# A change to a kernel

A Trainium2 kernel in raw Bass. Each change is traced through the code before it is run; then its result is given, and at the end why.

## The inputs

From the reference program:

~~~python
D_MODEL = 1024
BATCH = 1
SEQ = 256
DEPTH = 2
GRID_W = 64
CTX_LEN = 256
N_MIXERS = 2
N_RET_LAYERS = (DEPTH + 1) // 2
N_DIFF_LAYERS = DEPTH // 2
RET_HEADS = 4
RET_DK = D_MODEL // RET_HEADS
RET_DV = 2 * RET_DK
RET_CHUNK = 128
RET_IN = 2 * RET_HEADS * RET_DK + 3 * RET_HEADS * RET_DV
DIFF_HEADS = 8
DIFF_D = D_MODEL // (2 * DIFF_HEADS)
DIFF_Q_BLOCK = 128
FFN_HIDDEN = ((8 * D_MODEL // 3 + 127) // 128) * 128
CONV_W = 3
ROPE_BASE = 10000.0
EPS = 1e-6
DEPTH_2 = 1
HEAD_DIM = 64
N_HEADS_A = 8
N_HEADS_B = 8
D_A = N_HEADS_A * HEAD_DIM
D_B = N_HEADS_B * HEAD_DIM
N_IDX_HEADS = 8
IDX_DIM = 64
D_RNN = 512
N_RNN_BLOCKS = 8
RNN_BLOCK = D_RNN // N_RNN_BLOCKS
CONV_WIDTH = 4
LRU_C = 8.0
D_FF = 4 * D_MODEL
MOBA_BLOCK = 256
MOBA_TOPK = 3
DSA_MAX_TOPK = 256
Q_BLOCK = 128
N_BUCKETS = 32
MAX_DISTANCE = 128
N_BRANCHES = 3
N_ATTN_HEADS = N_HEADS_A + N_HEADS_B
NEG = -1e30
D_IN = sum(IN_SPLITS)
IN_OFFSETS = tuple(int(o) for o in np.cumsum(IN_SPLITS)[:-1])
def setup_inputs(seed=0):
    out = dict(first_inputs(seed))
    for name, value in second_inputs(seed + 1).items():
        if name != "x":
            out[name + "_2"] = value
    return out
def setup_inputs(seed=0):
    import zlib
    import numpy as np
    out = dict(_drawn_inputs(seed))
    spreads = {}
    factors = {'diff_lq1': 2.963,
     'diff_lk1': 4.29,
     'diff_lq2': 2.922,
     'diff_lk2': 3.953,
     'ffn_conv_b': 5.168,
     'b_r_2': 8.0,
     'b_i_2': 4.522}
    for name, (base, spread) in spreads.items():
        noise = np.random.default_rng([zlib.crc32(name.encode()), seed]).standard_normal(out[name].shape)
        drawn = base * np.exp(spread * noise) if base else spread * noise
        out[name] = __import__('jax').numpy.asarray(drawn.astype(out[name].dtype))
    for name, factor in factors.items():
        out[name] = (out[name] * factor).astype(out[name].dtype)
    return out
~~~

## The kernel

This version passes the check below. Parts that the changes do not touch are left out, as marked.

~~~python
import math
from contextlib import ExitStack
import numpy as np
import concourse.bass as bass
from concourse import mybir
ALU = mybir.AluOpType
ACT = mybir.ActivationFunctionType
AX = mybir.AxisListType
F32 = mybir.dt.float32
F32R = mybir.dt.float32r
BF16 = mybir.dt.bfloat16
P = 128
D = 1024
KD = D // P
SEQ, CTX = 256, 256
TOK = SEQ + CTX
# ... lines 17 to 20 left out
FT = FH // P
# ... lines 22 to 28 left out
UNIT = 1024
SLOTS = 4
# ... lines 31 to 40 left out
    half = width // 2
# ... lines 42 to 95 left out
    for k, q0, w, _ in blocks:
# ... lines 97 to 103 left out
MIXG0, MLPG0, CW0, CB0, BR0, BI0, LAM0, SUB0 = 64, 72, 80, 96, 100, 104, 108, 112
class Track:
    def __init__(self, eng):
        self.eng, self.n, self.i, self.per, self.start, self.last = eng, {}, None, {}, {}, None
# ... lines 108 to 110 left out
    def mark(self, ins, sem):
        ins.then_inc(sem, 1)
        self.n[sem.name] = self.n.get(sem.name, 0) + 1
        self.last = sem
    def settle(self):
        if self.last is not None:
            self.eng.wait_ge(self.last, self.value(self.last))
# ... lines 118 to 127 left out
        self.base, self.i, self.per, self.start = 0, None, 0, 0
    def now(self):
        return self.base if self.i is None else self.base + self.i * self.per
    def next(self):
        v = self.now()
        self.base += 1
        return v
# ... lines 135 to 142 left out
def build(nc, a, out):
    ctx = ExitStack()
    with ctx:
        def sb(name, shape, dt=F32):
            return ctx.enter_context(nc.sbuf_tensor(name, shape, dt))
        def sem(name):
            return ctx.enter_context(nc.semaphore(name))
# ... lines 150 to 152 left out
        wh = sb("wh", [P, SLOTS, UNIT], F32R)
        wl = sb("wl", [P, SLOTS, UNIT], F32R)
        uh = sb("uh", [P, KD, TOK], F32R)
        ul = sb("ul", [P, KD, TOK], F32R)
# ... lines 157 to 160 left out
        res = sb("res", [P, 4, D])
        junk = sb("junk", [P, D], BF16)
        ident = sb("ident", [P, P])
# ... lines 164 to 166 left out
        gcol = sb("gcol", [P, 113])
# ... lines 168 to 171 left out
        acol = sb("acol", [P, 2, 8])
        st = sb("st", [P, 80])
# ... lines 174 to 176 left out
        epsc = sb("epsc", [P, 1])
# ... lines 178 to 180 left out
        ps = ctx.enter_context(nc.psum_tensor("ps", [P, 8, 512], F32))
# ... lines 182 to 205 left out
        xn = area(8, 4, D)
        ptmp = area(0, 4, 512)
        gb = area(44, 2, D)
        gn = area(52, D)
        ytmp = area(60, 2, D)
        aring = area(71, 2, UNIT)
        rows_a, xt = [area(8 + 4 * t, D) for t in range(4)], area(24, KD, TOK)
        first = [area(kb, UNIT) for kb in (0, 4, 40, 44, 54, 58, 71, 75)]
# ... lines 214 to 223 left out
        ah8, al8 = (v[:, :, :].rearrange("p j (k n) -> p (j k) n", k=2) for v in (ah, al))
# ... lines 225 to 260 left out
        def mcols(k, c0, n):
            return mcol[:, layer[0], k, c0:c0 + n]
        layer = [0]
        main, side = 0, 4
# ... lines 265 to 282 stand in the diff
        def turned_bank(i, h):
# ... lines 284 to 289 left out
        def tiles_of(nt, part):
            return range(part * nt // 2, (part + 1) * nt // 2)
# ... lines 292 to 298 left out
        unit_used = sem("unit_used")
        turned = sem("turned")
        act_evac = sem("act_evac")
        emptied = sem("emptied")
        act_own = sem("act_own")
        vec_own = sem("vec_own")
# ... lines 305 to 324 left out
        rows_done = sem("rows_done")
        h_ready = sem("h_ready")
        rms_done = sem("rms_done")
        rstd_ready = sem("rstd_ready")
# ... lines 329 to 334 stand in the diff
        z_abs, lg_exp, lg_ready = sem("z_abs"), sem("lg_exp"), sem("lg_ready")
# ... lines 336 to 377 left out
        def _(sp):
# ... lines 379 to 494 left out
        def _(pe):
            S, G, A = Count(), Count(), Count()
            def open_group():
                half = 4 * (G.base % 2)
                g = G.next()
                if not (isinstance(g, int) and g < 2):
                    pe.wait_ge(emptied, g - 1)
                return half
            def three(o, lh, ll, rh, rl, first, last):
                pe.matmul(o, lh, rh, start=first, stop=False)
                pe.matmul(o, lh, rl, start=False, stop=False)
                return pe.matmul(o, ll, rh, start=False, stop=last)
# ... lines 507 to 547 left out
            def step_down(bank0, tiles, first, last, late=True, kt=None, half=False, src=None, finish=False, apart=False):
# ... lines 549 to 552 left out
                for p, some in enumerate(passes):
# ... lines 554 to 556 left out
                    for j in range(SLOTS):
# ... lines 558 to 570 left out
                        if p == len(passes) - 1:
                            mm.then_inc(unit_used, 1)
                        elif j == SLOTS - 1:
                            mm.then_inc(rows_done, 1)
            def finish_apart(bank0, tiles):
                for c in range(2):
                    for j in range(SLOTS):
                        for t in tiles:
                            mm = three(ps[:, bank0(t) + c, :], ah[:, j, t * P:(t + 1) * P], al[:, j, t * P:(t + 1) * P],
                                       wh[:, j, c * 512:c * 512 + 512], wl[:, j, c * 512:c * 512 + 512], False, j == SLOTS - 1)
# ... lines 581 to 587 stand in the diff
                pe.transpose(ps[:, side, 0:n], rows[0:n, batch, :], ident[0:n, 0:n]).then_inc(turned, 1)
            row_groups = Count()
            def begin_row():
                G.next()
# ... lines 592 to 623 stand in the diff
            def all_emptied():
                pe.wait_ge(emptied, G.now())
# ... lines 626 to 645 left out
            def turn_table():
# ... lines 647 to 649 left out
                pe.matmul(ps[0:16, side, 0:384], tab, hot, start=True, stop=True).then_inc(turned, 1)
# ... lines 651 to 1007 left out
            def project_qk(i):
# ... lines 1009 to 1018 left out
                for x, tiles in enumerate(passes):
                    for j in range(SLOTS):
# ... lines 1021 to 1030 left out
                        if x == len(passes) - 1:
                            mm.then_inc(unit_used, 1)
                        yield SLOTS * x + j
            def project_v(i):
# ... lines 1035 to 1039 left out
                for j in units():
# ... lines 1041 to 1047 left out
                    mm.then_inc(unit_used, 1)
                    yield j
                values_group[0] = g + 1
            def attend_early(p, j):
# ... lines 1052 to 1057 left out
                    if p:
                        turn_dy(p - 1)
# ... lines 1060 to 1065 stand in the diff
                pe.wait_ge(dpt_ready, DH - 2)
                for s in range(2):
                    base = S.next() * SLOTS
# ... lines 1069 to 1074 stand in the diff
                                pe.wait_ge(dyt_lo, LAST + 1 + k % 2 if apart else k // 2 + 1)
                                for t in z:
# ... lines 1077 to 1079 left out
                                if 1 in z:
                                    mm.then_inc(unit_used, 1)
                                elif j == 3:
                                    mm.then_inc(rows_done, 1)
# ... lines 1084 to 1102 left out
            for k in project_heads():
# ... lines 1104 to 1112 left out
                elif k == 4:
                    values(LAST, range(1, 2))
# ... lines 1115 to 1121 stand in the diff
                step_features(SEQ, fresh=True)
                step_features(SEQ)
# ... lines 1124 to 1131 stand in the diff
                pe.wait_ge(emptied, g - 1)
                for j in units(fresh):
# ... lines 1134 to 1144 left out
                    mm.then_inc(unit_used, 1)
                    yield j, 4 - half
            def other_emptied():
                pe.wait_ge(emptied, G.now() - 1)
# ... lines 1149 to 1280 left out
            for _ in mix_step("t"):
# ... lines 1282 to 1290 stand in the diff
                            mm = three(ps[:, half + 2 * t + c, :], lh8[:, kt + j, t * P:(t + 1) * P], ll8[:, kt + j, t * P:(t + 1) * P],
                                       wh[:, j, c * 512:(c + 1) * 512], wl[:, j, c * 512:(c + 1) * 512],
                                       first and j == 0, last and j == SLOTS - 1)
                        if t:
                            mm.then_inc(unit_used, 1)
# ... lines 1296 to 1301 stand in the diff
                    mm = pe.transpose(ps[:, half + 2 * t + f // 4, (f % 4) * P:(f % 4 + 1) * P],
                                      mg[:, 2 * t + f // 4, (f % 4) * P:(f % 4 + 1) * P], ident[:, :])
                mm.then_inc(mg_turned, 1)
            for kt in (0, 4):
                pe.wait_ge(yab_lo, 2 + kt // 2)
# ... lines 1307 to 1310 left out
            ctx_h, ctx_l = uh[:, :, SEQ:TOK], ul[:, :, SEQ:TOK]
# ... lines 1312 to 1319 left out
            for t, j in rows_by_tile(half, ctx_h, ctx_l, 0, True, False, wo_rows):
                if (t, j) == (0, 0):
# ... lines 1322 to 1330 stand in the diff
                step_features(SEQ, fresh=True)
# ... lines 1332 to 1336 left out
        def _(act):
            T = Track(act)
            W, S, Q = Count(), Count(), Count()
# ... lines 1340 to 1342 left out
            def split(size=UNIT, late=None, n=0, units=range(SLOTS)):
                s = W.next() if units[-1] == SLOTS - 1 else W.now()
                if late:
                    A.next()
                for j in units:
                    act.wait_ge(raw_loaded[j], s * 32 + 32)
                    if not (isinstance(s, int) and s == 0):
                        act.wait_ge(unit_used, s * SLOTS + (j - SLOTS + 1))
                    T.mark(act.activation(wh[:, j, 0:size], raw[:, j, 0:size], ACT.Copy), hi_done)
                    if late:
                        T.mark(act.activation(ah[:, j, 0:n], late(j), ACT.Copy), ak_hi)
            def step_full():
# ... lines 1355 to 1357 left out
                act.wait_ge(unit_used, S.next() * SLOTS + SLOTS)
                return half
            def group_full():
                half = 4 * (par.base % 2)
                par.next()
                T.settle()
                act.wait_ge(turned, Q.next() + 1)
                return half
# ... lines 1366 to 1373 left out
            def row_square(src, t, square, root, done):
                T.settle()
                T.mark(act.activation(junk[:, :], src, ACT.Square, scale=float(D) ** -0.5,
                                      accum_out=st[:, square + t:square + t + 1]), act_own)
# ... lines 1378 to 1389 left out
            def split_rows(part, s, units):
                W.next() if units[-1] == SLOTS - 1 else None
                step = S_RETO + RH * part + s
                for j in units:
                    act.wait_ge(raw_loaded[j], step * 32 + 32)
                    act.wait_ge(unit_used, step * SLOTS + (j - SLOTS + 1))
# ... lines 1396 to 1401 left out
            def rms(tiles, src, width, cols, waits=None):
                for t in tiles:
                    if waits:
                        waits(t)
                    if T.last is not None:
                        T.settle()
                    T.mark(act.activation(junk[:, 0:width], src(t), ACT.Square, scale=float(width) ** -0.5,
                                          accum_out=st[:, cols[0] + t:cols[0] + t + 1]), act_own)
                T.settle()
# ... lines 1411 to 1437 stand in the diff
                T.settle()
# ... lines 1439 to 1442 left out
            halves = [0]
            def shift(k, f):
                return 0.0 if shift0[0] is None else mcols(k, shift0[0] + f, 1)
# ... lines 1446 to 1598 left out
            act.wait_ge(acol_ready, norms[0])
# ... lines 1600 to 1607 left out
            def project(source, n, after):
                act.wait_ge(emptied, after)
                T.settle()
                split(512, lambda j: source(4 + j // 2), n)
                with act.Fori(0, 4) as i:
                    W.enter(i, 1)
                    A.enter(i, 1)
                    T.enter(i, {hi_done: 4, ak_hi: 4})
                    split(UNIT, lambda j: source(i * 4 + (6 + j)), n)
                W.leave(4)
                A.leave(4)
                T.leave(4)
                S.base += 6
            def rows_full(part):
                if part == 0:
                    projections[0] += 1
# ... lines 1624 to 1642 stand in the diff
                p = par.base % 2
                hb = step_full()
                for m in range(2):
                    T.mark(act.activation(lin[:, p, m, 0:n], ps[:, hb + 2 + m, 0:n], ACT.Identity,
                                          scale=conv_col(n, ft + (FT + m)), bias=conv_col(n, ft + (3 * FT + m))),
# ... lines 1648 to 1650 left out
            first = par.now()
            for i in range(11):
                if i == 0:
                    act.wait_ge(unit_used, S_UP0 * SLOTS)
# ... lines 1655 to 1742 left out
            def take_dy(i, heads=range(2)):
# ... lines 1744 to 1746 left out
                T.mark(act.activation(ah8[:, k:k + n, :], ps[:, heads_v + turned_bank(i, heads[0]), o:o + n * SEQ].rearrange("p (h n) -> p h n", h=n), ACT.Copy,
                                      scale=lamt[:, 5:6]), dyt_hi)
# ... lines 1749 to 1790 left out
                root_values(range(h, h + 1))
# ... lines 1792 to 1800 stand in the diff
                    c.enter(i, n)
                T.enter(i, {hi_done: 8, act_evac: 2, act_own: 2, ffn_lin: 2})
# ... lines 1803 to 1810 left out
            start_late(lambda j: hid2[:, j, :], SEQ, first + 2)
            split(units=range(3, 4))
# ... lines 1813 to 1821 stand in the diff
            def read_values(dst):
                hb = step_full()
                T.mark(act.activation(dst, ps[:, hb, :], ACT.Copy), act_evac)
# ... lines 1825 to 1829 left out
            def softmax(n, wide):
# ... lines 1831 to 1833 left out
                for x in range(4) if wide else range(4, 8):
                    c0, w = (x * SEQ, SEQ) if x < 4 else (1024 + (x - 4) * P, P)
                    T.mark(act.activation(e[:, c0:c0 + w], e[:, c0:c0 + w], ACT.Exp, bias=st[:, c + x:c + 1 + x],
                                          accum_out=st[:, c + 8 + x:c + 9 + x]), exp_done if x == 7 else act_own)
# ... lines 1838 to 1965 left out
            split()
# ... lines 1967 to 1978 stand in the diff
                T.mark(act.activation(hid3[:, ds(k, 4), :], ps[:, hb:hb + 4, 0:SEQ], ACT.Relu), act_evac)
            first = par.now()
# ... lines 1981 to 1992 left out
            act.wait_ge(emptied, par.now())
# ... lines 1994 to 2003 left out
            rows_full(0)
            wait_residual(0)
            T.mark(rms((0,), lambda t: res[:, t, :], D, (0, 4)), rms_done)
# ... lines 2007 to 2013 stand in the diff
                if c == 0:
                    T.mark(act.activation(st[:, 3:4], st[:, 1:2], ACT.Identity, bias=epsc[:, 0:1]), act_own)
            T.mark(act.activation(st[:, 5:6], st[:, 2:3], ACT.Sqrt, bias=st[:, 3:4]), rms_done)
        @block.vector
        def _(vec):
            T = Track(vec)
            W, S, Q, par, E = Count(), Count(), Count(), Count(), Count()
            norms = [0]
            def split(size=UNIT, late=None, n=0, units=range(SLOTS)):
                s = W.next() if units[-1] == SLOTS - 1 else W.now()
                x = A.next() if late else None
                for j in units:
                    vec.wait_ge(hi_done, s * SLOTS + (j + 1))
                    T.mark(vec.tensor_tensor(wl[:, j, 0:size], raw[:, j, 0:size], wh[:, j, 0:size], ALU.subtract), lo_done)
                    if late:
                        vec.wait_ge(ak_hi, x * SLOTS + (j + 1))
                        T.mark(vec.tensor_tensor(al[:, j, 0:n], late(j), ah[:, j, 0:n], ALU.subtract), ak_lo)
            def step_full():
# ... lines 2032 to 2034 left out
                vec.wait_ge(unit_used, S.next() * SLOTS + SLOTS)
                return half
            def group_full():
                half = 4 * (par.base % 2)
                par.next()
                T.settle()
                vec.wait_ge(turned, Q.next() + 1)
                return half
            def tick(sem):
                T.settle()
                T.mark(vec.memset(spare[:, :], 0.0), sem)
            def act_read():
                vec.wait_ge(act_evac, E.next() + 1)
# ... lines 2048 to 2050 left out
            def take_cols(dst, n):
                group_full()
                src = ps[:, side, 0:n]
                if len(dst.shape) == 3:
                    src = src.rearrange("p (a b) -> p a b", a=dst.shape[1])
# ... lines 2056 to 2091 left out
            def own(ins):
                T.mark(ins, vec_own)
                T.settle()
            def scales(gain0, scale0):
                T.settle()
                for k in range(2):
                    T.mark(vec.scalar_tensor_tensor(out=acol[:, k, :], in0=mcols(k, scale0, 8), scalar=1.0,
                                                    in1=gcol[:, gain0:gain0 + 8], op0=ALU.add, op1=ALU.mult), (vec_own, acol_ready)[k])
            def apply_odd(p, j, hb, x, k, shift0):
                if j == 0:
                    vec.wait_ge(part_turned, p + 1)
                f = 2 * j + 1
                T.mark(vec.tensor_scalar(x[:, f, :], normed_out(hb, f), acol[:, k, f:f + 1], mcols(k, shift0 + f, 1),
                                         ALU.mult, ALU.add), part_odd)
# ... lines 2106 to 2118 left out
            def split_rows(part, s, units):
                a = A.next() if units[-1] == SLOTS - 1 else A.now()
                w = W.next() if units[-1] == SLOTS - 1 else W.now()
                for j in units:
                    vec.wait_ge(hi_done, w * SLOTS + j + 1)
                    T.mark(vec.tensor_tensor(wl[:, j, :], raw[:, j, :], wh[:, j, :], ALU.subtract), lo_done)
# ... lines 2125 to 2167 stand in the diff
            def log_sigmoid():
# ... lines 2169 to 2377 left out
            def project(source, n, nt, gate_dmas):
                T.settle()
                split(512, lambda j: source(4 + j // 2), n)
                with vec.Fori(0, 3) as i:
                    W.enter(i, 1)
                    A.enter(i, 1)
                    T.enter(i, {lo_done: 4, ak_lo: 4})
                    split(UNIT, lambda j: source(i * 4 + (6 + j)), n)
                W.leave(3)
                A.leave(3)
                T.leave(3)
                take_gates(nt, gate_dmas)
                split(UNIT, lambda j: source(18 + j), n)
                S.base += 6
            def take_gates(nt, dmas):
# ... lines 2393 to 2395 left out
                gates[0] += 16 * dmas
# ... lines 2397 to 2417 stand in the diff
                seqs = n // SEQ
# ... lines 2419 to 2612 left out
            for h in range(2):
# ... lines 2614 to 2621 stand in the diff
                T.enter(i, {lo_done: 8, emptied: 2, vec_own: 6, ffn_conv: 2})
# ... lines 2623 to 2630 left out
            start_late(lambda j: hid2[:, j, :], SEQ)
# ... lines 2632 to 2639 stand in the diff
                close()
# ... lines 2641 to 2876 left out
            parts(3)
# ... lines 2878 to 2903 stand in the diff
                act_read()
# ... lines 2905 to 2926 left out
            T.leave(7)
# ... lines 2928 to 2937 stand in the diff
            def by_root(t, parts):
                vec.wait_ge(rms_done, rms_parts[0] + 1 + t)
# ... lines 2940 to 2955 stand in the diff
                r = 0
                for v in parts:
                    n = int(np.prod(v.shape)) // P
                    src = bass.AP(v.tensor, v.offset, [[P, n], [1, P]])
                    pool.dma_start(rows[r:r + n, batch, :], src).then_inc(rows_loaded[batch], 16)
                    r += n
            def load_residual():
                pool.dma_start(res[:, 0:2, :], a["x"][0].rearrange("(t p) n -> p t n", p=P)).then_inc(x_loaded, 16)
                pool.dma_start(res[:, 2:4, :], a["ctx"][0].rearrange("(t p) n -> p t n", p=P)).then_inc(ctx_loaded, 16)
            pool.memset(c32[:, :, :], 0.0).then_inc(cvec_zero, 1)
            pool.dma_start(ident[:, :], a["k_ident"]).then_inc(ident_loaded, 16)
            pool.dma_start(picks[:, :], a["k_pick"]).then_inc(pick_loaded, 16)
            pool.wait_ge(cvec_zero, 1)
            pool.memset(epsc[:, :], EPS).then_inc(eps_set, 1)
# ... lines 2970 to 2980 left out
            def load_gates(l, conds, part, gain):
                for c in range(conds):
                    pool.dma_start(gb[:, c, :], mods[l, c, part * D:(part + 1) * D].unsqueeze(0).to_broadcast([P, D])).then_inc(gate_loaded, 16)
# ... lines 2984 to 3054 left out
~~~

## The check

Each version is built for the chip and then run in the instruction-level simulator with its race detector on. The run must end, and the outputs must be finite and agree with the reference within bounds. A version can fail by a data race, a semaphore race, a deadlock, NaN or inf, wrong values, a read of memory that it has not written, or a refusal by the build. The simulator fills memory that was never written with NaN and refuses most reads of bytes that still belong to an earlier tile.

## Change 1, to the kernel above

~~~diff
--- before.py
+++ after.py
@@ -265,18 +265,11 @@
         def normed_out(hb, f):
             c = (f // 2 % 2) * SEQ
             return ps[:, hb + 2 * (f % 2) + f // 4, c:c + SEQ]
-        def parts_of(u, nt, half):
-            if nt == 4:
-                return u[:, half * 4:half * 4 + 4, :], ptmp
-            return (u[:, half * 4:half * 4 + 4, 0:SEQ],
-                    ptmp.rearrange("p b (c n) -> p (b c) n", c=2)[:, half * 4:half * 4 + 4, :])
-        def blocks_of(nt, half, mine):
-            if nt == 4:
-                return [(b, c, half * 4 + b, c) for b in (2 * mine, 2 * mine + 1) for c in range(2)]
-            return [(mine, c, half * 4 + 2 * mine + c, 0) for c in range(2)]
-        def normed_block(nt, half, b, c):
-            x = parts_of(uh, nt, half)[1]
-            return x[:, b, c * 256:(c + 1) * 256] if nt == 4 else x[:, 2 * b + c, :]
+        def pair_of(u, q):
+            return u[:, 2 * q:2 * q + 2, 0:SEQ]
+        normed = ptmp.rearrange("p b (c n) -> p (b c) n", c=2)
+        def turned_tile(half, f, c0, c1):
+            return ps[:, half + f % 2, (f % 4) // 2 * 256 + c0:(f % 4) // 2 * 256 + c1]
         def score_bank(i, h, t):
             return 0 if (h, t) == ((1, 1) if i == LAST else (1, 0)) else 2
         LAST = DH // 2 - 1
@@ -329,6 +322,7 @@
         xn_vec = sem("xn_vec")
         acol_ready = sem("acol_ready")
         u_half = sem("u_half")
+        half_done, y_squared = sem("half_done"), sem("y_squared")
         u_high = sem("u_high")
         u_low = sem("u_low")
         gate_loaded = sem("gate_loaded")
@@ -581,7 +575,7 @@
                         if c:
                             mm.then_inc(unit_used, 1)
                         elif j == SLOTS - 1:
-                            mm.then_inc(rows_done, 1)
+                            mm.then_inc(half_done, 1)
             def turn_rows(batch, n, loads):
                 pe.wait_ge(rows_loaded[batch], 16 * loads)
                 begin_row()
@@ -592,32 +586,26 @@
                 if row_groups.next():
                     pe.wait_ge(emptied, row_groups.now() - 1)
             turned_norms = [0]
-            def turn_normed(nt):
+            def turn_normed(first, second):
                 halves = [open_group()]
                 turned_norms[0] += 1
-                def turn(hb, half, part):
-                    for b in range(4):
-                        for t in tiles_of(nt, part):
-                            f = half * 4 + b
-                            o = ps[:, hb + b, t * P:(t + 1) * P] if nt == 4 else \
-                                ps[:, hb + b // 2, (b % 2) * 256 + t * P:(b % 2) * 256 + (t + 1) * P]
-                            mm = pe.transpose(o, xn[:, t, f * P:(f + 1) * P], ident[:, :])
-                    return mm
-                for part in range(2):
-                    for t in tiles_of(nt, part):
-                        vec_turned[0] += 1
-                        pe.wait_ge(xn_vec, vec_turned[0])
-                    for half in range(2):
-                        if half and not part:
-                            if turned_norms[0] > 0:
-                                keep_clock(ps[:, halves[0] + 3, 384:TOK], 12)
-                            halves.append(open_group())
-                        mm = turn(halves[half], half, part)
-                        if part:
-                            mm.then_inc(turned, 1)
-                    if not part and turned_norms[0] > 0:
-                        keep_clock(ps[:, halves[0] + 3, 384:TOK], 6)
-            vec_turned = [0]
+                def turn(half, t, f):
+                    return pe.transpose(turned_tile(halves[half], f, t * P, (t + 1) * P), xn[:, t, f * P:(f + 1) * P], ident[:, :])
+                n = 3 * turned_norms[0] - 2
+                pe.wait_ge(xn_vec, n)
+                for f in range(4):
+                    turn(0, 0, f)
+                keep_clock(ps[:, halves[0] + 3, 384:TOK], first)
+                halves.append(open_group())
+                for f in range(4, KD):
+                    turn(1, 0, f)
+                keep_clock(ps[:, halves[0] + 3, 384:TOK], second)
+                for f in range(KD):
+                    if f % 4 == 0:
+                        pe.wait_ge(xn_vec, n + 1 + f // 4)
+                    mm = turn(f // 4, 1, f)
+                    if f % 2:
+                        mm.then_inc(turned, 1)
             def keep_clock(o, n):
                 for _ in range(n):
                     pe.matmul(o, ident[:, :], ident[:, :], start=True, stop=True)
@@ -1060,6 +1048,16 @@
                 elif j == 2:
                     score(p, 1, 0)
                     score(p, 1, 1)
+            def heads_apart(units):
+                for c in range(2):
+                    for j in units:
+                        k = SLOTS + j
+                        mm = three(ps[:, heads_q + 2 + c, :], ah8[:, k, P:2 * P], al8[:, k, P:2 * P],
+                                   wh[:, j, c * 512:(c + 1) * 512], wl[:, j, c * 512:(c + 1) * 512], k == 0, k == KD - 1)
+                        if c:
+                            mm.then_inc(unit_used, 1)
+                        elif j == units[-1]:
+                            mm.then_inc(half_done, 1)
             def project_heads():
                 G.next()
                 pe.wait_ge(dqkt_ready, DH // 2)
@@ -1069,6 +1067,9 @@
                     for half in (range(0, 2), range(2, 4)):
                         apart = s == 1 and half[0] == 2
                         for z in ((0,), (1,)) if apart else ((0, 1),):
+                            if z == (1,):
+                                heads_apart(half)
+                                continue
                             for j in half:
                                 pe.wait_ge(lo_done, base + j + 1)
                                 k = 4 * s + j
@@ -1115,7 +1116,7 @@
                     turn_dy(LAST, range(0, 1))
                 elif k == 5:
                     turn_dy(LAST, range(1, 2))
-            turn_normed(2)
+            turn_normed(10, 4)
             with pe.Fori(0, 5) as i:
                 S.enter(i, 2)
                 G.enter(i, 2)
@@ -1124,8 +1125,8 @@
             S.leave(5)
             G.leave(5)
             step_features(SEQ)
-            project(2, 6, half=True)
-            turn_normed(2)
+            project(2, 6, half=True, apart=True)
+            turn_normed(10, 4)
             def mix_step(kind, n=512, fresh=False):
                 g = G.next()
                 half = 4 * (g % 2)
@@ -1282,9 +1283,12 @@
                 pass
             for _ in mix_step("t"):
                 pass
-            def rows_by_tile(half, lh8, ll8, kt, first, last, done):
+            def rows_by_tile(half, lh8, ll8, kt, first, last, done, apart=False):
                 base = S.next() * SLOTS
                 for t in range(2):
+                    if t and apart:
+                        tile_apart(half, lh8, ll8, kt)
+                        continue
                     for j in range(SLOTS):
                         pe.wait_ge(lo_done, base + j + 1)
                         for c in range(2):
@@ -1296,6 +1300,15 @@
                         elif j == SLOTS - 1:
                             mm.then_inc(done, 1)
                         yield t, j
+            def tile_apart(half, lh8, ll8, kt):
+                for c in range(2):
+                    for j in range(SLOTS):
+                        mm = three(ps[:, half + 2 + c, :], lh8[:, kt + j, P:2 * P], ll8[:, kt + j, P:2 * P],
+                                   wh[:, j, c * 512:(c + 1) * 512], wl[:, j, c * 512:(c + 1) * 512], False, j == SLOTS - 1)
+                        if c:
+                            mm.then_inc(unit_used, 1)
+                        elif j == SLOTS - 1:
+                            mm.then_inc(half_done, 1)
             def turn_merged(t, half):
                 pe.wait_ge(merged, t + 1)
                 for f in range(KD):
@@ -1322,9 +1335,9 @@
                     turn_merged(1, 4 - half)
                 elif (t, j) == (0, 3):
                     pe.wait_ge(mg_lo, 2)
-            for _ in rows_by_tile(half, ctx_h, ctx_l, 4, False, True, rows_done):
+            for _ in rows_by_tile(half, ctx_h, ctx_l, 4, False, True, rows_done, apart=True):
                 pass
-            turn_normed(2)
+            turn_normed(8, 3)
             with pe.Fori(0, 4) as i:
                 S.enter(i, 2)
                 G.enter(i, 2)
@@ -1411,27 +1424,49 @@
                 n = len(tiles)
                 return act.activation(st[:, cols[1] + tiles[0]:cols[1] + tiles[0] + n],
                                       st[:, cols[0] + tiles[0]:cols[0] + tiles[0] + n], ACT.Sqrt, bias=epsc[:, 0:1])
-            def norm_rows(nt, part):
-                tiles = tiles_of(nt, part)
+            def square_half(src, c, done):
+                T.settle()
+                T.mark(act.activation(junk[:, 0:512], src, ACT.Square, scale=float(D) ** -0.5,
+                                      accum_out=st[:, 1 + c:2 + c]), done)
+                T.settle()
+                if c == 0:
+                    T.mark(act.activation(st[:, 3:4], st[:, 1:2], ACT.Identity, bias=epsc[:, 0:1]), act_own)
+            def root_halves(done):
+                T.settle()
+                T.mark(act.activation(st[:, 5:6], st[:, 2:3], ACT.Sqrt, bias=st[:, 3:4]), done)
+            def norm_first():
                 rms_parts[0] += 1
                 if rms_parts[0] > 1:
                     act.wait_ge(rstd_ready, rms_parts[0] - 1)
-                T.mark(rms(tiles, lambda t: res[:, t, :], D, (0, 4)), rms_done)
+                T.mark(rms((0,), lambda t: res[:, t, :], D, (0, 4)), rms_done)
+            def norm_second():
+                rms_parts[0] += 1
+                for c in range(2):
+                    wait_residual(1 + c)
+                    if c == 0:
+                        act.wait_ge(rstd_ready, rms_parts[0] - 1)
+                    square_half(res[:, 1, c * 512:c * 512 + 512], c, act_own)
+                    if c == 0:
+                        yield
+                root_halves(rms_done)
             rms_parts = [0]
-            def prep(nt):
+            def prep():
                 norms[0] += 1
                 act.wait_ge(acol_ready, norms[0])
-                for half in range(2):
-                    hb = group_full()
-                    for b, c, f, k in blocks_of(nt, half, 0):
-                        T.mark(act.activation(normed_block(nt, half, b, c), ps[:, hb + b, c * 256:(c + 1) * 256],
-                                              ACT.Identity, scale=acol[:, k, f:f + 1], bias=shift(k, f)), act_own)
+                for q in range(SLOTS):
+                    if q % 2 == 0:
+                        hb = group_full()
+                    else:
+                        act.wait_ge(turned, Q.next() + 1)
+                    f = 2 * q
+                    T.mark(act.activation(normed[:, f, :], turned_tile(hb, f, 0, SEQ), ACT.Identity,
+                                          scale=acol[:, 0, f:f + 1], bias=shift(0, f)), act_own)
+                    halves[0] += 1
                     T.settle()
-                    u, x = parts_of(uh, nt, half)
-                    T.mark(act.activation(u[:, 0:2, :], x[:, 0:2, :], ACT.Copy), u_high)
-                    halves[0] += 1
                     act.wait_ge(u_half, halves[0])
-                    T.mark(act.activation(u[:, 2:4, :], x[:, 2:4, :], ACT.Copy), act_evac)
+                    T.mark(act.activation(pair_of(uh, q), pair_of(normed, q), ACT.Copy), u_high)
+                    if q < 2:
+                        split(units=range(2 + q, 3 + q))
             def start_late(src, n, done):
                 if done:
                     act.wait_ge(emptied, done)
@@ -1624,19 +1659,27 @@
                     act.wait_ge(rows_done, projections[0] + 1)
                 else:
                     act.wait_ge(unit_used, S.now() * SLOTS)
-            def finish_rows(nt):
-                halves = [4 * ((par.base + z) % 2) for z in range(nt // 2)]
-                par.base += nt // 2
-                bank = lambda t: halves[t // 2] + 2 * (t % 2)
-                for part in range(2):
-                    rows_full(part)
-                    T.mark(rms(tiles_of(nt, part), lambda t: ps[:, bank(t):bank(t) + 2, :], D, (0, 4)), act_evac)
-                    split(units=range(part, part + 1))
-                    wait_residual(part)
-                    norm_rows(nt, part)
-                split(units=range(2, SLOTS))
+            def finish_rows():
+                hb = 4 * (par.next() % 2)
+                rows_full(0)
+                T.settle()
+                T.mark(act.activation(junk[:, :], ps[:, hb:hb + 2, :], ACT.Square, scale=float(D) ** -0.5,
+                                      accum_out=st[:, 0:1]), y_squared)
+                T.settle()
+                T.mark(act.activation(st[:, 4:5], st[:, 0:1], ACT.Sqrt, bias=epsc[:, 0:1]), act_evac)
+                split(units=range(0, 1))
+                act.wait_ge(half_done, projections[0])
+                square_half(ps[:, hb + 2, :], 0, y_squared)
+                wait_residual(0)
+                norm_first()
+                rows_full(1)
+                square_half(ps[:, hb + 3, :], 1, y_squared)
+                root_halves(act_evac)
+                split(units=range(1, 2))
+                for _ in norm_second():
+                    pass
             def wait_residual(part):
-                act.wait_ge(h_ready, 2 * projections[0] - 1 + part)
+                act.wait_ge(h_ready, 3 * projections[0] - 2 + part)
             projections = [0]
             F = Count()
             def read_ffn(ft, n):
@@ -1792,9 +1835,9 @@
             for h in range(2):
                 take_dy(LAST, range(h, h + 1))
             S.base += 2
-            finish_rows(2)
+            finish_rows()
             shift0[0] = 24
-            prep(2)
+            prep()
             first = par.now()
             with act.Fori(0, 5) as i:
                 for c, n in ((W, 2), (S, 2), (par, 2), (F, 2)):
@@ -1813,9 +1856,9 @@
             read_ffn(20, SEQ)
             project(lambda k: hid2[:, k, :], SEQ, par.now())
             roots_next()
-            finish_rows(2)
+            finish_rows()
             shift0[0] = None
-            prep(2)
+            prep()
             def read_half(dst):
                 hb = step_full()
                 T.mark(act.activation(dst[:, 0:2, :], ps[:, hb:hb + 2, 0:SEQ], ACT.Copy), act_evac)
@@ -1967,12 +2010,13 @@
             S.base += 2
             par.next()
             roots_next()
-            for part in range(2):
-                rows_full(part)
-                wait_residual(part)
-                norm_rows(2, part)
-                split(units=range(2 * part, 2 * part + 2))
-            prep(2)
+            rows_full(0)
+            wait_residual(0)
+            norm_first()
+            split(units=range(0, 1))
+            for _ in norm_second():
+                split(units=range(1, 2))
+            prep()
             def read_hidden(k):
                 split()
                 hb = step_full()
@@ -2007,7 +2051,7 @@
             wait_residual(1)
             for c in range(2):
                 if c:
-                    act.wait_ge(h_ready, 2 * projections[0] + 1)
+                    wait_residual(2)
                 T.mark(act.activation(junk[:, 0:512], res[:, 1, c * 512:c * 512 + 512], ACT.Square, scale=float(D) ** -0.5,
                                       accum_out=st[:, 1 + c:2 + c]), act_own)
                 T.settle()
@@ -2125,43 +2169,48 @@
                     vec.wait_ge(ak_hi, a * SLOTS + j + 1)
                     o = part * SEQ
                     T.mark(vec.tensor_tensor(al[:, j, o:o + SEQ], yt[:, 4 * s + j, o:o + SEQ], ah[:, j, o:o + SEQ], ALU.subtract), ak_lo)
-            def norm_rows(nt, part, early=()):
-                tiles = tiles_of(nt, part)
+            def norm_rows(t, parts):
                 rms_parts[0] += 1
-                if early:
-                    split(units=early)
                 vec.wait_ge(rms_done, rms_parts[0])
-                T.mark(vec.reciprocal(st[:, 8 + tiles[0]:9 + tiles[-1]], st[:, 4 + tiles[0]:5 + tiles[-1]]), rstd_ready)
-                T.settle()
-                for t in tiles:
-                    T.mark(vec.tensor_scalar(xn[:, t, :], res[:, t, :], st[:, 8 + t:9 + t], None, ALU.mult), xn_vec)
+                T.mark(vec.reciprocal(st[:, 8 + t:9 + t], st[:, 4 + t:5 + t]), rstd_ready)
+                T.settle()
+                for o in parts:
+                    T.mark(vec.tensor_scalar(xn[:, t, o], res[:, t, o], st[:, 8 + t:9 + t], None, ALU.mult), xn_vec)
             rms_parts, highs = [0], [0]
-            def prep(nt, gain0, scale0):
-                for k in range(nt // 2):
-                    if scale0 is None:
-                        ins = vec.tensor_copy(acol[:, k, :], gcol[:, gain0:gain0 + 8])
-                    else:
-                        ins = vec.scalar_tensor_tensor(out=acol[:, k, :], in0=mcols(k, scale0, 8), scalar=1.0,
-                                                       in1=gcol[:, gain0:gain0 + 8], op0=ALU.add, op1=ALU.mult)
-                    T.mark(ins, acol_ready if k == nt // 2 - 1 else vec_own)
-                for half in range(2):
-                    if half:
-                        split(units=range(2, 3))
-                    hb = group_full()
-                    mine = blocks_of(nt, half, 1)
-                    for b, c, f, k in mine:
-                        T.mark(vec.tensor_scalar(normed_block(nt, half, b, c), ps[:, hb + b, c * 256:(c + 1) * 256],
-                                                 acol[:, k, f:f + 1],
-                                                 mcols(k, scale0 - 8 + f, 1) if scale0 is not None else 0.0,
-                                                 ALU.mult, ALU.add), u_half if (b, c, f, k) == mine[-1] else vec_own)
-                    u, x = parts_of(uh, nt, half)
-                    low = parts_of(ul, nt, half)[0]
+            whole, parted = (slice(0, D),), (slice(0, 512), slice(512, D))
+            def scales(gain0, scale0):
+                if scale0 is None:
+                    ins = vec.tensor_copy(acol[:, 0, :], gcol[:, gain0:gain0 + 8])
+                else:
+                    ins = vec.scalar_tensor_tensor(out=acol[:, 0, :], in0=mcols(0, scale0, 8), scalar=1.0,
+                                                   in1=gcol[:, gain0:gain0 + 8], op0=ALU.add, op1=ALU.mult)
+                T.mark(ins, acol_ready)
+            def prep(scale0):
+                def apply_odd(q, hb):
+                    f = 2 * q + 1
+                    T.mark(vec.tensor_scalar(normed[:, f, :], turned_tile(hb, f, 0, SEQ), acol[:, 0, f:f + 1],
+                                             mcols(0, scale0 - 8 + f, 1) if scale0 is not None else 0.0, ALU.mult, ALU.add), u_half)
+                def low(q):
                     highs[0] += 1
+                    T.settle()
                     vec.wait_ge(u_high, highs[0])
-                    T.mark(vec.tensor_tensor(low[:, 0:2, :], x[:, 0:2, :], u[:, 0:2, :], ALU.subtract), u_low)
-                    tick(emptied)
-                    act_read()
-                    T.mark(vec.tensor_tensor(low[:, 2:4, :], x[:, 2:4, :], u[:, 2:4, :], ALU.subtract), u_low)
+                    T.mark(vec.tensor_tensor(pair_of(ul, q), pair_of(normed, q), pair_of(uh, q), ALU.subtract), u_low)
+                hb = group_full()
+                apply_odd(0, hb)
+                vec.wait_ge(turned, Q.next() + 1)
+                apply_odd(1, hb)
+                low(0)
+                split(units=range(1, 2))
+                hb = group_full()
+                apply_odd(2, hb)
+                low(1)
+                tick(emptied)
+                vec.wait_ge(turned, Q.next() + 1)
+                apply_odd(3, hb)
+                low(2)
+                split(units=range(2, 3))
+                low(3)
+                tick(emptied)
                 split(units=range(3, 4))
             layer[0] = 0
             A = Count()
@@ -2397,21 +2446,32 @@
                 vec.wait_ge(gate_loaded, gates[0])
                 for k in range(nt // 2):
                     T.mark(vec.tensor_tensor(gb[:, k, :], gb[:, k, :], gn, ALU.mult), vec_own)
-            def finish_rows(nt):
-                half = 4 * (par.base % 2)
-                par.next()
-                for t in range(2):
-                    b, y = half + 2 * t, ytmp[:, t, :]
-                    act_read()
-                    T.settle()
-                    own(vec.reciprocal(st[:, 8 + t:9 + t], st[:, 4 + t:5 + t]))
-                    T.mark(vec.scalar_tensor_tensor(out=y.rearrange("p (c n) -> p c n", c=2), in0=ps[:, b:b + 2, :],
-                                                    scalar=st[:, 8 + t:9 + t],
-                                                    in1=gb[:, 0, :].rearrange("p (c n) -> p c n", c=2),
-                                                    op0=ALU.mult, op1=ALU.mult), (vec_own, emptied)[t])
-                    T.settle()
-                    T.mark(vec.tensor_tensor(res[:, t, :], res[:, t, :], y, ALU.add), h_ready)
-                    norm_rows(nt, t, range(t, t + 1))
+            squared = [0]
+            def gate_y(b, t, o, done):
+                squared[0] += 1
+                vec.wait_ge(y_squared, squared[0])
+                n = (o.stop - o.start) // 512
+                T.settle()
+                T.mark(vec.tensor_tensor(ytmp[:, t, o].rearrange("p (c n) -> p c n", c=n), ps[:, b:b + n, :],
+                                         gb[:, 0, o].rearrange("p (c n) -> p c n", c=n), ALU.mult), done)
+            def add_gated(t, parts):
+                act_read()
+                T.settle()
+                own(vec.reciprocal(st[:, 8 + t:9 + t], st[:, 4 + t:5 + t]))
+                for o in parts:
+                    T.mark(vec.scalar_tensor_tensor(out=res[:, t, o], in0=ytmp[:, t, o], scalar=st[:, 8 + t:9 + t],
+                                                    in1=res[:, t, o], op0=ALU.mult, op1=ALU.add), h_ready)
+            def finish_rows(gain0, scale0):
+                half = 4 * (par.next() % 2)
+                gate_y(half, 0, whole[0], vec_own)
+                add_gated(0, whole)
+                gate_y(half + 2, 1, parted[0], vec_own)
+                norm_rows(0, whole)
+                gate_y(half + 3, 1, parted[1], emptied)
+                add_gated(1, parted)
+                scales(gain0, scale0)
+                split(units=range(0, 1))
+                norm_rows(1, parted)
             def read_ffn(ft, n):
                 p = par.base % 2
                 hb = step_full()
@@ -2614,8 +2674,8 @@
                 take_dy(LAST, range(h, h + 1))
             S.base += 2
             take_gates(2, 2)
-            finish_rows(2)
-            prep(2, 48, 32)
+            finish_rows(48, 32)
+            prep(32)
             with vec.Fori(0, 5) as i:
                 for c, n in ((W, 2), (S, 2), (par, 2), (F, 2), (E, 2)):
                     c.enter(i, n)
@@ -2632,8 +2692,8 @@
             split(units=range(3, 4))
             read_ffn(20, SEQ)
             project(lambda k: hid2[:, k, :], SEQ, 2, 2)
-            finish_rows(2)
-            prep(2, MIXG0, None)
+            finish_rows(MIXG0, None)
+            prep(None)
             def read_half(dst):
                 hb = step_full()
                 T.mark(vec.tensor_copy(dst[:, 2:4, :], ps[:, hb + 2:hb + 4, 0:SEQ]), vec_own)
@@ -2878,26 +2938,26 @@
             take_merged(1, 4 - half)
             tick(emptied)
             par.base += 1
-            def add_plain(part):
-                hb = 4 * (par.base % 2)
-                if part == 0:
-                    plain[0] += 1
-                    vec.wait_ge(rows_done, 3 + plain[0])
-                else:
-                    vec.wait_ge(unit_used, S.now() * SLOTS)
-                    par.next()
-                T.settle()
-                r2 = res[:, part, :].rearrange("p (c n) -> p c n", c=2)
-                T.mark(vec.tensor_tensor(r2, r2, ps[:, hb + 2 * part:hb + 2 * part + 2, :], ALU.add), h_ready)
-            plain = [0]
+            def add_plain(t, c, n):
+                T.settle()
+                o = slice(c * 512, (c + n) * 512)
+                T.mark(vec.tensor_tensor(res[:, t, o].rearrange("p (c n) -> p c n", c=n), res[:, t, o].rearrange("p (c n) -> p c n", c=n),
+                                         ps[:, hb + 2 * t + c:hb + 2 * t + c + n, :], ALU.add), h_ready)
             split()
             S.base += 2
-            for part in range(2):
-                add_plain(part)
-                if part:
-                    tick(emptied)
-                norm_rows(2, part, range(2) if part else ())
-            prep(2, MLPG0, None)
+            hb = 4 * (par.next() % 2)
+            vec.wait_ge(rows_done, 4)
+            add_plain(0, 0, 2)
+            vec.wait_ge(half_done, 3)
+            add_plain(1, 0, 1)
+            norm_rows(0, whole)
+            scales(MLPG0, None)
+            split(units=range(0, 1))
+            vec.wait_ge(unit_used, S.now() * SLOTS)
+            add_plain(1, 1, 1)
+            tick(emptied)
+            norm_rows(1, parted)
+            prep(None)
             def read_hidden(k):
                 split()
                 step_full()
@@ -2928,10 +2988,6 @@
             S.base += 8
             vec.wait_ge(gain_loaded, 16)
             hb = 4 * (par.base % 2)
-            def add_half(c):
-                o = slice(c * 512, c * 512 + 512)
-                T.settle()
-                T.mark(vec.tensor_tensor(res[:, 1, o], res[:, 1, o], ps[:, hb + 2 + c, :], ALU.add), h_ready)
             def by_gain(t, o):
                 T.settle()
                 T.mark(vec.tensor_tensor(fout[:, t, o], res[:, t, o], gn[:, o], ALU.mult), vec_own)
@@ -2940,16 +2996,17 @@
                 own(vec.reciprocal(st[:, 8 + t:9 + t], st[:, 4 + t:5 + t]))
                 for o in parts:
                     T.mark(vec.tensor_scalar(fout[:, t, o], fout[:, t, o], st[:, 8 + t:9 + t], None, ALU.mult), out_ready)
-            add_plain(0)
-            by_gain(0, slice(0, D))
-            vec.wait_ge(rows_done, 3 + plain[0] + 1)
-            add_half(0)
-            by_root(0, [slice(0, D)])
-            by_gain(1, slice(0, 512))
+            vec.wait_ge(rows_done, 5)
+            add_plain(0, 0, 2)
+            by_gain(0, whole[0])
+            vec.wait_ge(half_done, 4)
+            add_plain(1, 0, 1)
+            by_root(0, whole)
+            by_gain(1, parted[0])
             vec.wait_ge(unit_used, S.now() * SLOTS)
-            add_half(1)
-            by_gain(1, slice(512, D))
-            by_root(1, [slice(0, 512), slice(512, D)])
+            add_plain(1, 1, 1)
+            by_gain(1, parted[1])
+            by_root(1, parted)
         @block.gpsimd
         def _(pool):
             def load_rows(batch, parts):
~~~

### Trace

**Step 1. Hunks in order.**
- Helpers: `parts_of`, `blocks_of` and `normed_block` go. `pair_of`, `normed` (a view of `ptmp`) and `turned_tile` arrive. `turned_tile` uses banks `half + f % 2`, column 0 or 256.
- New semaphores `half_done` and `y_squared`.
- `finish_apart` increments `half_done` in place of `rows_done`.
- `turn_normed(first, second)`: three `xn_vec` counts and four `turned` increments per norm.
- `heads_apart`, `tile_apart` and `project(..., apart=True)`: tile 1's last units run column half by column half.
- ACT: `square_half`, `root_halves`, `norm_first`, `norm_second`, a new `prep` and `finish_rows`, and `wait_residual` at `3 * projections[0] - 2 + part`.
- Vector: new `norm_rows`, `whole`/`parted`, `scales`, `prep`, `gate_y`, `add_gated`, `finish_rows` and `add_plain`; call sites follow.

**Step 2. Do the `half_done` and `rows_done` counts agree?** `heads_apart(range(2, 4))` increments `half_done` at c=0, j=3, giving 1. The down projection with `apart=True` gives 2, `tile_apart` 3, the final projection 4. ACT waits `projections[0]` = 1 and 2; Vector waits 3 and 4. `rows_done` still gets one per projection, from the tile 0 pass, so the waits 2, 3, 4, 5 stand. The body of `step_down` that calls `finish_apart` is left out.

**Step 3. `unit_used` in `heads_apart`.** Units 0 and 1 of step s=1 run with `z = (0, 1)` and increment there. Units 2 and 3 increment at c=1. That is four per step, as `S.now() * SLOTS` needs. Operands k=6, 7 were already waited on by `z = (0,)`, which waits `dyt_lo` at LAST+1 and LAST+2. `start` is `k == 0`, never true here, so accumulation continues.

**Step 4. `h_ready`.** `add_gated(0, whole)` marks once and `add_gated(1, parted)` twice; `add_plain` does the same over three calls. For projection 1 the waits are 1, 2, 3; for projection 2 they are 4, 5, 6. The final code's `wait_residual(2)` becomes 3·4 = 12. The counts match.

**Step 5. `y_squared` and `act_evac`.** ACT marks `y_squared` three times per `finish_rows`: the whole of tile 0, then each half of tile 1. `gate_y` waits in that order, so Vector reads a bank only after ACT's square has finished there. `act_evac` is marked by the two roots and read by two `act_read` calls. The old `prep` had two of each, and both sides are removed.

**Step 6. `xn_vec` and `turned`.** With `n = 3 * turned_norms[0] - 2`, the first norm waits 1, then 2 at f=0 and 3 at f=4. Vector marks 1 for tile 0 and 2 for tile 1, the halves covering f 0..3 and 4..7. `turned` rises after f=1, 3, 5, 7; ACT and Vector each take four `Q.next()`. No deadlock shows.

**Step 7. Bank use in `turn_normed`.** With halves[0]=0, f=0 and f=2 both write bank 0, and f=1 and f=3 write bank 1. `turned` rises after f=1, at which ACT reads `turned_tile(hb, 0, 0, SEQ)`, bank 0 columns 0..255. PE meanwhile issues f=2 for t=1 into bank 0 columns 384..511, and nothing makes it wait. Does any line order them? The only wait in the loop is `if f % 4 == 0`, so f=2 has none. The PSUM page of the Trainium skill says a TensorE write and a ScalarE read of one bank and quadrant at once collide, even at disjoint columns. Vector on bank 1 against f=3 has the same shape. Whether it overlaps depends on timing: the two short transposes may end before the readers start. This stays a possible bank conflict.

**Step 8. `emptied`.** `tick(emptied)` after `low(1)` follows `u_high` count 2, so both q=0 and q=1 reads of the first half are over. The second tick follows `low(3)`. That makes two ticks for two opened groups.

**Step 9. `u_low`.** It was four marks of feature pairs and is still four, in ascending pairs. `low(q)` settles Vector's odd feature, then waits `u_high`; ACT waits `u_half` before copying the pair. Those reads are ordered.

**Step 10. Names in the Vector block.** The unchanged code already holds `def scales(gain0, scale0):` with `for k in range(2)`, writing `acol[:, k, :]` from `mcols(k, scale0, 8)`, and marking `(vec_own, acol_ready)[k]`. The diff adds a second `def scales(gain0, scale0):` in the same function, which writes `acol[:, 0, :]` only. Are the two in separate scopes? Both stand at the indentation of `own`, `split_rows` and `norm_rows`, inside the one `_(vec)`. The later definition rebinds the name.

**Step 11. Which calls see the new one?** The new definition stands ahead of `layer[0] = 0` and `A = Count()`, after which the engine's program is emitted. The call of the old `scales` is in left-out lines. It belongs to the engine's program, which follows the definitions; a helper's call would also resolve to the later binding when it runs. Either way the replaced body runs. The signature matches, so Python raises nothing, and `acol_ready` still rises by one, so ACT's `act.wait_ge(acol_ready, norms[0])` is met.

**Step 12. Who else writes `acol[:, 1, :]`?** The old `prep` wrote index `k` for `range(nt // 2)`, which is only 0 with nt=2, and it is gone. The outer `apply_odd(p, j, hb, x, k, shift0)` reads `acol[:, k, f:f + 1]` as a scalar operand, and the first layer has two conditions, x and ctx. With k=1 it reads bytes of `acol = sb("acol", [P, 2, 8])` that no printed line now writes. If no left-out line writes them either, the simulator holds NaN there, and the read is one of memory that it has not written.

**Step 13. Does the new inner `apply_odd` also clobber?** It is nested inside `prep`, so the outer one survives. `parted` and `whole` are new names. The shadowing stops at `scales`.

**Step 14. Weighing.** The `scales` shadowing acts on every schedule and in the first layer's norm, ahead of the first `turn_normed`. The bank overlap of step 7 is later and depends on timing. The forecast is NaN spreading from the second row of `acol`, which no printed line now writes; the same fault could be reported as a read of unwritten memory. The remaining doubt is the left-out lines.

Verdict before the run: it produces NaN or inf (chance of passing: 13 in 100).

### Result

The version failed with a data race.

~~~text
PsumBankConflict: PSUM bank conflict (core 0): DVE READ(ps) and the earlier PE WRITE(ps) both use PSUM bank 1, partitions 0-31, and nothing orders them: the earlier instruction is PE instruction #5252 and engine DVE is only synchronized with PE instructions through #5250.
Prior Instruction I-6644 :  PE Matmult out=[dt.float32@ps_set+896:[[4096, 128], [1, 128]]] in=[dt.float32@ident_set:[[128, 128], [1, 128]], dt.float32@arena_set+3456:[[20224, 128], [1, 128]]] start_tensor_calc=True stop_tensor_calc=True is_transpose=True tile_size=(128, 128) tile_position=(0, 0)  update:S[turned]++1
Current Instruction I-13831 : DVE TensorScalarPtr wait:S[turned]>=7 out=[dt.float32@arena_set+256:[[20224, 128], [1, 256]]] in=[dt.float32@ps_set+512:[[4096, 128], [1, 256]], dt.float32@acol_set+1:[[16, 128], [1, 1]], dt.float32@mcol_set+121:[[192, 128], [1, 1]]] op0=AluOpType.mult reverse0=False op1=AluOpType.add reverse1=False apply_transpose=False is_tensor_scalar_addr=False is_scalar_tensor_tensor=False is_tensor_tensor_scan=False negate_second_output=False  update:S[u_half]++1
~~~

## Trying a fix

Step 7 found this fault. The PE write at ps+896, #5252, is f=3 of tile 1 in bank 1; DVE's `turned>=7` covers only #5250 before it reads ps+512, f=1. A repair must give every feature its own bank. Step 10's second `scales` also needs its own name.

~~~diff
--- before.py
+++ after.py
@@ -270,5 +270,5 @@
         normed = ptmp.rearrange("p b (c n) -> p (b c) n", c=2)
         def turned_tile(half, f, c0, c1):
-            return ps[:, half + f % 2, (f % 4) // 2 * 256 + c0:(f % 4) // 2 * 256 + c1]
+            return ps[:, half + f % 4, c0:c1]
         def score_bank(i, h, t):
             return 0 if (h, t) == ((1, 1) if i == LAST else (1, 0)) else 2
@@ -2179,5 +2179,5 @@
             rms_parts, highs = [0], [0]
             whole, parted = (slice(0, D),), (slice(0, 512), slice(512, D))
-            def scales(gain0, scale0):
+            def row_scales(gain0, scale0):
                 if scale0 is None:
                     ins = vec.tensor_copy(acol[:, 0, :], gcol[:, gain0:gain0 + 8])
@@ -2470,5 +2470,5 @@
                 gate_y(half + 3, 1, parted[1], emptied)
                 add_gated(1, parted)
-                scales(gain0, scale0)
+                row_scales(gain0, scale0)
                 split(units=range(0, 1))
                 norm_rows(1, parted)
@@ -2952,5 +2952,5 @@
             add_plain(1, 0, 1)
             norm_rows(0, whole)
-            scales(MLPG0, None)
+            row_scales(MLPG0, None)
             split(units=range(0, 1))
             vec.wait_ge(unit_used, S.now() * SLOTS)
~~~

With `half + f % 4`, a pair is read from two banks while PE writes the other two, and the second four features use the other half. `keep_clock` stays in columns 384 to 511 of bank 3, before any reader is released. The group now uses bank 2 as well, which the `emptied` wait of `open_group` should cover. The rename restores the older `scales` for left-out callers. The remaining risk is a fault that the first report hid, likely in the left-out code. Chance of passing: 77 in 100.

The patched version passed the check.

The pass confirms that one bank per feature removes the reported conflict; the patched version was not run on a chip. This cures the fault: no wait is added, and the early `turned` marks stay. The transposes of each group now spread over four banks of its half instead of two. The try's "must give every feature its own bank" is too strict: raising `turned` only after the last transpose of a half, as before the change, would also order the pair. No run tested the rename to `row_scales` alone, so it is not proven necessary. That left-out callers use the older `scales` is a guess at left-out lines.

## Why change 1 failed

The deciding rule is in the PSUM page of the Trainium skill: two engines on one bank and quadrant at once collide, even at disjoint columns. Before the change, `mm.then_inc(turned, 1)` followed the last transpose of each half, so no reader could start while PE still wrote that half's banks.

On a chip, an overlap in time gives `PSUM_COLLISION` and mostly wrong reads. Whether the timing would overlap is not run.

The trace in hindsight. Step 7 found the reported pair, "Vector on bank 1 against f=3", then filed it as "a possible bank conflict" that "depends on timing". Step 14 ranked it below the `scales` fault. The check runs a race detector: an unordered pair suffices, and step 7 had already shown that f=2 and f=3 carry no wait. That settled the outcome without knowing durations.

Steps 10 to 12 concern the rebinding of `scales`. The printed definitions do clash in one function, but step 11 placed the call of the old one by inference, since it is left out. NaN from `acol[:, 1, :]` is therefore not shown: the failing run reported the conflict, and the patched version no longer has the clash.

Step 14 also put the `scales` fault "ahead of the first `turn_normed`". If it acts there, it did not stop the run before the conflict was found.

To carry over. When a change signals a reader after part of a group of transposes or other TensorE writes to PSUM, list the bank and quadrants of every write still to be issued. If one shares the reader's bank and quadrant and nothing orders it, count that as a certain failure under a race detector, whatever the columns or timing.
